# Repacked modulation weights: whole-unit loads for the first modulation stage, packed row loads for the later ones, and a new issue order in the prologue

A Trainium2 kernel in Tile, reviewed for correctness before it was run.

## The reference

~~~python
import jax
import jax.numpy as jnp
from jax import lax
import numpy as np
D_MODEL = 1024
BATCH = 1
SEQ = 512
DEPTH = 2
GRID_W = 64
CTX_LEN = 256
N_GROUPS = 4
GROUP_W = D_MODEL // N_GROUPS
MIX_W = N_GROUPS * GROUP_W
GLA_HEADS = 4
GLA_DK = GROUP_W // (2 * GLA_HEADS)
GLA_DV = GROUP_W // GLA_HEADS
GLA_RANK = 16
GLA_GATE_NORMALIZER = 16.0
GLA_LOG_DECAY_MIN = -1.0
GLA_CHUNK = 64
POOL_WINDOWS = (2, 4, 8, 16)
POOL_CH = GROUP_W // len(POOL_WINDOWS)
SGU_CHUNK = 128
SGU_HEADS = 4
SGU_HD = GROUP_W // SGU_HEADS
CONV_WIDTH = 31
FFN_HIDDEN = 2816
FFN_CONV = 3
GLA_QK = GLA_HEADS * GLA_DK
COLS_A = 2 * GLA_QK + 2 * GROUP_W + 2 * GLA_RANK
COLS_B = GROUP_W
COLS_C = 2 * GROUP_W
COLS_D = 2 * GROUP_W
IN_COLS = COLS_A + COLS_B + COLS_C + COLS_D
MIX_SPLITS = (COLS_A, COLS_A + COLS_B, COLS_A + COLS_B + COLS_C)
GLA_SPLITS = (GLA_QK, 2 * GLA_QK, 2 * GLA_QK + GROUP_W, 2 * GLA_QK + 2 * GROUP_W,
              2 * GLA_QK + 2 * GROUP_W + GLA_RANK)
ALPHA = (2 * DEPTH) ** 0.25
BETA = (8 * DEPTH) ** -0.25
EPS = 1e-6
kernel_name = 'hybrid_parallel_mixer_dit_block'
def _norm(x):
    x32 = x.astype(jnp.float32)
    mu = jnp.mean(x32, axis=-1, keepdims=True)
    var = jnp.mean(jnp.square(x32 - mu), axis=-1, keepdims=True)
    return ((x32 - mu) * lax.rsqrt(var + EPS)).astype(x.dtype)
def layer_norm(x, w, b):
    return _norm(x) * w + b
def modulate(x, shift, scale):
    return _norm(x) * (1 + scale) + shift
def split_heads(t, h):
    b, l, _ = t.shape
    return t.reshape(b, l, h, -1).transpose(0, 2, 1, 3)
def merge_heads(t):
    b, h, l, d = t.shape
    return t.transpose(0, 2, 1, 3).reshape(b, l, h * d)
def _to_chunks(t):
    b, h, l, d = t.shape
    return t.reshape(b, h, l // GLA_CHUNK, GLA_CHUNK, d)
def gla_chunk_summaries(k, v, g):
    cum = jnp.cumsum(g, axis=3)
    cum_last = cum[:, :, :, -1, :]
    k_dec = k * jnp.exp(cum_last[:, :, :, None, :] - cum)
    kv = jnp.einsum('bhncd,bhnce->bhnde', k_dec, v)
    return cum, kv, jnp.exp(cum_last)
def gla_chunk_states(kv, decay, s0):
    def step(s, inp):
        kv_n, dec_n = inp
        return dec_n[..., None] * s + kv_n, s
    s_fin, s_start = lax.scan(step, s0, (jnp.moveaxis(kv, 2, 0), jnp.moveaxis(decay, 2, 0)))
    return jnp.moveaxis(s_start, 0, 2), s_fin
def gla_scan(q, k, v, g, s0):
    b, h, l, dv = v.shape
    q, k, v, g = (_to_chunks(t) for t in (q, k, v, g))
    cum, kv, decay = gla_chunk_summaries(k, v, g)
    s_start, s_fin = gla_chunk_states(kv, decay, s0)
    q_in = q * jnp.exp(cum)
    k_in = k * jnp.exp(-cum)
    tri = jnp.tril(jnp.ones((GLA_CHUNK, GLA_CHUNK), dtype=bool))
    a = jnp.where(tri, jnp.einsum('bhncd,bhnsd->bhncs', q_in, k_in), 0.0)
    o = jnp.einsum('bhncs,bhnse->bhnce', a, v) + jnp.einsum('bhncd,bhnde->bhnce', q_in, s_start)
    return o.reshape(b, h, l, dv), s_fin
def gla_final_state(k, v, g, s0):
    _, kv, decay = gla_chunk_summaries(_to_chunks(k), _to_chunks(v), _to_chunks(g))
    _, s_fin = gla_chunk_states(kv, decay, s0)
    return s_fin
def gla_log_decay(z_low, w_up, b_up):
    logit = z_low @ w_up + b_up
    return jnp.maximum(jax.nn.log_sigmoid(logit) / GLA_GATE_NORMALIZER, GLA_LOG_DECAY_MIN)
def gla_mixer(za_lat, za_ctx, w_gate, b_gate, norm_w, with_ctx_out):
    def prep(za):
        q, k, v, r, low_f, low_b = jnp.split(za.astype(jnp.float32), GLA_SPLITS, axis=-1)
        q = split_heads(q, GLA_HEADS) * GLA_DK ** -0.5
        k = split_heads(k, GLA_HEADS)
        v = split_heads(v, GLA_HEADS)
        g_f = split_heads(gla_log_decay(low_f, w_gate[0], b_gate[0]), GLA_HEADS)
        g_b = split_heads(gla_log_decay(low_b, w_gate[1], b_gate[1]), GLA_HEADS)
        return q, k, v, r, g_f, g_b
    def readout(o, r, dtype):
        o = o * lax.rsqrt(jnp.mean(jnp.square(o), axis=-1, keepdims=True) + EPS)
        return (merge_heads(o) * norm_w * jax.nn.silu(r)).astype(dtype)
    flip = lambda t: jnp.flip(t, axis=2)
    s0 = jnp.zeros((za_ctx.shape[0], GLA_HEADS, GLA_DK, GLA_DV), jnp.float32)
    qc, kc, vc, rc, gfc, gbc = prep(za_ctx)
    if with_ctx_out:
        oc_f, s_f = gla_scan(qc, kc, vc, gfc, s0)
        oc_b, s_b = gla_scan(flip(qc), flip(kc), flip(vc), flip(gbc), s0)
        y_ctx = readout(oc_f + flip(oc_b), rc, za_ctx.dtype)
    else:
        s_f = gla_final_state(kc, vc, gfc, s0)
        s_b = gla_final_state(flip(kc), flip(vc), flip(gbc), s0)
        y_ctx = None
    q, k, v, r, g_f, g_b = prep(za_lat)
    o_f, _ = gla_scan(q, k, v, g_f, s_f)
    o_b, _ = gla_scan(flip(q), flip(k), flip(v), flip(g_b), s_b)
    return readout(o_f + flip(o_b), r, za_lat.dtype), y_ctx
def pool_mixer(zb, pool_w, pool_scale):
    b, l, _ = zb.shape
    x32 = zb.astype(jnp.float32)
    cs = jnp.concatenate([jnp.zeros((b, 1, GROUP_W), jnp.float32), jnp.cumsum(x32, axis=1)], axis=1)
    t = jnp.arange(l)
    outs = []
    for gi, w in enumerate(POOL_WINDOWS):
        lo = jnp.clip(t - w // 2, 0, l)
        hi = jnp.clip(t + w - w // 2, 0, l)
        sl = slice(gi * POOL_CH, (gi + 1) * POOL_CH)
        mean = (cs[:, hi, sl] - cs[:, lo, sl]) / (hi - lo).astype(jnp.float32)[None, :, None]
        outs.append(mean - x32[:, :, sl])
    y = jnp.stack(outs, axis=2).astype(zb.dtype)
    y = jnp.einsum('blgc,gcd->blgd', y, pool_w).reshape(b, l, GROUP_W)
    return y * pool_scale
def sgu_mixer(zc, sgu_w, sgu_b, ln_w, ln_b):
    z = jax.nn.gelu(zc)
    u, v = jnp.split(z, 2, axis=-1)
    v = layer_norm(v, ln_w, ln_b)
    b, l, _ = v.shape
    vh = v.reshape(b, l // SGU_CHUNK, SGU_CHUNK, SGU_HEADS, SGU_HD)
    s = jnp.einsum('hts,bnshd->bnthd', sgu_w, vh) + sgu_b.T[:, :, None]
    return u * s.reshape(b, l, GROUP_W)
def conv_module(zd, conv_w, conv_b, ln_w, ln_b):
    a, g = jnp.split(zd, 2, axis=-1)
    y = a * jax.nn.sigmoid(g)
    y = lax.conv_general_dilated(y, conv_w[:, None, :], window_strides=(1,),
                                 padding=[(CONV_WIDTH // 2, CONV_WIDTH // 2)],
                                 dimension_numbers=('NWC', 'WIO', 'NWC'),
                                 feature_group_count=GROUP_W) + conv_b
    return jax.nn.silu(layer_norm(y, ln_w, ln_b))
def conv_ffn(h, w_up, conv_w, w_down, rows, width):
    b, l, _ = h.shape
    u = (h @ w_up).reshape(b, rows, width, 2 * FFN_HIDDEN)
    u = lax.conv_general_dilated(u, conv_w[:, :, None, :], window_strides=(1, 1), padding='SAME',
                                 dimension_numbers=('NHWC', 'HWIO', 'NHWC'),
                                 feature_group_count=2 * FFN_HIDDEN)
    a, g = jnp.split(u.reshape(b, l, 2 * FFN_HIDDEN), 2, axis=-1)
    return (jax.nn.silu(g) * a) @ w_down
def token_mixer(h_lat, h_ctx, w_in, gla_w_gate, gla_b_gate, gla_norm_w, pool_w, pool_scale,
                sgu_w, sgu_b, sgu_ln_w, sgu_ln_b, cm_conv_w, cm_conv_b, cm_ln_w, cm_ln_b, w_out,
                with_ctx_out):
    def other_groups(z):
        _, zb, zc, zd = jnp.split(z, MIX_SPLITS, axis=-1)
        return [pool_mixer(zb, pool_w, pool_scale),
                sgu_mixer(zc, sgu_w, sgu_b, sgu_ln_w, sgu_ln_b),
                conv_module(zd, cm_conv_w, cm_conv_b, cm_ln_w, cm_ln_b)]
    z_lat = h_lat @ w_in
    z_ctx = h_ctx @ (w_in if with_ctx_out else w_in[:, :COLS_A])
    ya_lat, ya_ctx = gla_mixer(z_lat[..., :COLS_A], z_ctx[..., :COLS_A],
                               gla_w_gate, gla_b_gate, gla_norm_w, with_ctx_out)
    y_lat = jnp.concatenate([ya_lat] + other_groups(z_lat), axis=-1) @ w_out
    y_ctx = (jnp.concatenate([ya_ctx] + other_groups(z_ctx), axis=-1) @ w_out) if with_ctx_out else None
    return y_lat, y_ctx
def setup_inputs(seed: int = 0) -> dict:
    key = jax.random.key(seed)
    ks = jax.random.split(key, 26)
    def nrm(k, shape, scale):
        return jax.random.normal(k, shape, jnp.float32) * scale
    return {
        'x': nrm(ks[0], (BATCH, SEQ, D_MODEL), 1.0),
        'c': nrm(ks[1], (BATCH, D_MODEL), 1.0),
        'ctx': nrm(ks[2], (BATCH, CTX_LEN, D_MODEL), 1.0),
        'c_ctx': nrm(ks[3], (D_MODEL,), 1.0),
        'w_mod': nrm(ks[4], (DEPTH, D_MODEL, 6 * D_MODEL), 0.5 * D_MODEL ** -0.5),
        'b_mod': nrm(ks[5], (DEPTH, 6 * D_MODEL), 0.02),
        'w_in': nrm(ks[6], (DEPTH, D_MODEL, IN_COLS), D_MODEL ** -0.5),
        'gla_w_gate': nrm(ks[7], (DEPTH, 2, GLA_RANK, GLA_QK), GLA_RANK ** -0.5),
        'gla_b_gate': nrm(ks[8], (DEPTH, 2, GLA_QK), 0.02),
        'gla_norm_w': 1.0 + nrm(ks[9], (DEPTH, GROUP_W), 0.02),
        'pool_w': nrm(ks[10], (DEPTH, len(POOL_WINDOWS), POOL_CH, POOL_CH), POOL_CH ** -0.5),
        'pool_scale': 1.0 + nrm(ks[11], (DEPTH, GROUP_W), 0.02),
        'sgu_w': nrm(ks[12], (DEPTH, SGU_HEADS, SGU_CHUNK, SGU_CHUNK), SGU_CHUNK ** -0.5),
        'sgu_b': 1.0 + nrm(ks[13], (DEPTH, SGU_HEADS, SGU_CHUNK), 0.02),
        'sgu_ln_w': 1.0 + nrm(ks[14], (DEPTH, GROUP_W), 0.02),
        'sgu_ln_b': nrm(ks[15], (DEPTH, GROUP_W), 0.02),
        'cm_conv_w': nrm(ks[16], (DEPTH, CONV_WIDTH, GROUP_W), CONV_WIDTH ** -0.5),
        'cm_conv_b': nrm(ks[17], (DEPTH, GROUP_W), 0.02),
        'cm_ln_w': 1.0 + nrm(ks[18], (DEPTH, GROUP_W), 0.02),
        'cm_ln_b': nrm(ks[19], (DEPTH, GROUP_W), 0.02),
        'w_out': nrm(ks[20], (DEPTH, MIX_W, D_MODEL), BETA * MIX_W ** -0.5),
        'ffn_w_up': nrm(ks[21], (DEPTH, D_MODEL, 2 * FFN_HIDDEN), D_MODEL ** -0.5),
        'ffn_conv_w': nrm(ks[22], (DEPTH, FFN_CONV, FFN_CONV, 2 * FFN_HIDDEN), 1.0 / FFN_CONV),
        'ffn_w_down': nrm(ks[23], (DEPTH, FFN_HIDDEN, D_MODEL), BETA * FFN_HIDDEN ** -0.5),
        'post_ln_w': 1.0 + nrm(ks[24], (DEPTH, 2, D_MODEL), 0.02),
        'post_ln_b': nrm(ks[25], (DEPTH, 2, D_MODEL), 0.02),
    }
def reference(x, c, ctx, c_ctx, w_mod, b_mod, w_in, gla_w_gate, gla_b_gate, gla_norm_w,
              pool_w, pool_scale, sgu_w, sgu_b, sgu_ln_w, sgu_ln_b, cm_conv_w, cm_conv_b,
              cm_ln_w, cm_ln_b, w_out, ffn_w_up, ffn_conv_w, ffn_w_down, post_ln_w, post_ln_b):
    rows = x.shape[1] // GRID_W
    ctx_len = ctx.shape[1]
    sc = jax.nn.silu(c)
    sc_ctx = jax.nn.silu(c_ctx)
    for l in range(DEPTH):
        with_ctx_out = l < DEPTH - 1
        m_lat = jnp.split((sc @ w_mod[l] + b_mod[l])[:, None, :], 6, axis=-1)
        m_ctx = jnp.split(sc_ctx @ w_mod[l] + b_mod[l], 6, axis=-1)
        h_lat = modulate(x, m_lat[0], m_lat[1])
        h_ctx = modulate(ctx, m_ctx[0], m_ctx[1])
        y_lat, y_ctx = token_mixer(h_lat, h_ctx, w_in[l], gla_w_gate[l], gla_b_gate[l], gla_norm_w[l],
                                   pool_w[l], pool_scale[l], sgu_w[l], sgu_b[l], sgu_ln_w[l], sgu_ln_b[l],
                                   cm_conv_w[l], cm_conv_b[l], cm_ln_w[l], cm_ln_b[l], w_out[l],
                                   with_ctx_out)
        x = layer_norm(ALPHA * x + m_lat[2] * y_lat, post_ln_w[l, 0], post_ln_b[l, 0])
        h_lat = modulate(x, m_lat[3], m_lat[4])
        f_lat = conv_ffn(h_lat, ffn_w_up[l], ffn_conv_w[l], ffn_w_down[l], rows, GRID_W)
        x = layer_norm(ALPHA * x + m_lat[5] * f_lat, post_ln_w[l, 1], post_ln_b[l, 1])
        if with_ctx_out:
            ctx = layer_norm(ALPHA * ctx + m_ctx[2] * y_ctx, post_ln_w[l, 0], post_ln_b[l, 0])
            h_ctx = modulate(ctx, m_ctx[3], m_ctx[4])
            f_ctx = conv_ffn(h_ctx, ffn_w_up[l], ffn_conv_w[l], ffn_w_down[l], 1, ctx_len)
            ctx = layer_norm(ALPHA * ctx + m_ctx[5] * f_ctx, post_ln_w[l, 1], post_ln_b[l, 1])
    return x
_first_inputs = setup_inputs
def setup_inputs(seed=0):
    import zlib
    import numpy as np
    out = dict(_first_inputs(seed))
    spreads = {}
    factors = {'ctx': 8.0,
     'c_ctx': 8.0,
     'b_mod': 4.72,
     'gla_w_gate': 6.51,
     'gla_b_gate': 36.557,
     'gla_norm_w': 63.386,
     'pool_scale': 44.22,
     'sgu_b': 57.786,
     'sgu_ln_w': 61.458,
     'sgu_ln_b': 58.725,
     'cm_conv_b': 8.0,
     'cm_ln_w': 63.173,
     'cm_ln_b': 60.224}
    for name, (base, spread) in spreads.items():
        noise = np.random.default_rng([zlib.crc32(name.encode()), seed]).standard_normal(out[name].shape)
        drawn = base * np.exp(spread * noise) if base else spread * noise
        out[name] = jnp.asarray(drawn.astype(out[name].dtype))
    for name, factor in factors.items():
        out[name] = (out[name] * factor).astype(out[name].dtype)
    return out
_narrow_inputs = setup_inputs
def setup_inputs(seed=0):
    out = dict(_narrow_inputs(seed))
    wider = {'gla_norm_w': 4.34,
     'pool_scale': 4.35,
     'sgu_b': 4.39,
     'sgu_ln_w': 4.35,
     'sgu_ln_b': 4.36,
     'cm_ln_w': 4.2,
     'cm_ln_b': 4.09}
    for name, times in wider.items():
        mean = out[name].mean()
        out[name] = (mean + times * (out[name] - mean)).astype(out[name].dtype)
    return out
_drawn_inputs = setup_inputs
def setup_inputs(seed=0):
    import zlib
    import numpy as np
    out = dict(_drawn_inputs(seed))
    spreads = {}
    factors = {}
    for name, (base, spread) in spreads.items():
        noise = np.random.default_rng([zlib.crc32(name.encode()), seed]).standard_normal(out[name].shape)
        drawn = base * np.exp(spread * noise) if base else spread * noise
        out[name] = jnp.asarray(drawn.astype(out[name].dtype))
    for name, factor in factors.items():
        out[name] = (out[name] * factor).astype(out[name].dtype)
    return out
~~~

## The kernel before

This version passed the check below.

Parts that the change does not touch are left out, as marked.

~~~python
from contextlib import ExitStack
import numpy as np
import concourse.bass as bass
import concourse.tile as tile
from concourse import mybir
from concourse._compat import with_exitstack
F32 = mybir.dt.float32
F32R = mybir.dt.float32r
I32 = mybir.dt.int32
AF = mybir.ActivationFunctionType
ALU = mybir.AluOpType
AX = mybir.AxisListType
PSUM = bass.MemoryType.PSUM
DRAM = bass.MemoryType.DRAM
D = 1024
KT = 8
LAT = 512
CTX = 256
TOK = LAT + CTX
NT = TOK // 128
DEPTH = 2
HID = 2816
NF = HID // 128
ALPHA = (2 * DEPTH) ** 0.25
EPS = 1e-6
QSCALE = 32 ** -0.5
ZPAD = 8
ZW = ZPAD + LAT + 2 * ZPAD + CTX + ZPAD
CPAD = 15
CW = CPAD + LAT + 2 * CPAD + CTX + CPAD
COUT = CW - 2 * CPAD
CCTX = LAT + 2 * CPAD
CONSTS = [("tri_f", 128), ("tri_b", 128), ("str_f", 128), ("str_b", 128),
          ("msk_f", 64), ("msk_b", 64), ("ones", 64), ("hm", 4), ("sel8", 8), ("iedge", 32), ("iw", 2), ("bmT", 64), ("sel", 4), ("bgT", 16), ("ident", 128)]
MIXW = [("sgu_b", 256), ("sgu_lnw", 2), ("sgu_lnb", 2), ("gla_n", 2), ("sgu_wT", 512),
# ... lines 36 to 42 left out
CO, NCONST = offsets(CONSTS)
MO, NMIX = offsets(MIXW)
KORD = (0, 1, 6, 7, 2, 3, 4, 5)
PAIRS = ((0, 1), (3, 4), (2, 5))
@with_exitstack
def kernel_body(
    ctx: ExitStack,
    tc: tile.TileContext,
    xin: bass.AP,
    cT: bass.AP,
    crow: bass.AP,
    wmod: bass.AP,
    wmodT: bass.AP,
    bmod: bass.AP,
    w_feat: bass.AP,
    w_tokA: bass.AP,
    w_tokB: bass.AP,
    w_out: bass.AP,
    w_up: bass.AP,
    w_down: bass.AP,
    mixw: bass.AP,
    convw: bass.AP,
    post_w: bass.AP,
    post_b: bass.AP,
    consts: bass.AP,
    out: bass.AP,
):
    nc = tc.nc
    V, S, G, PE = nc.vector, nc.scalar, nc.gpsimd, nc.tensor
    base = ctx.enter_context(tc.tile_pool(name="base", bufs=1))
    hpool = ctx.enter_context(tc.tile_pool(name="hpool", bufs=1))
    wst = ctx.enter_context(tc.tile_pool(name="wst", bufs=3))
    whi = ctx.enter_context(tc.tile_pool(name="whi", bufs=4))
    wlo = ctx.enter_context(tc.tile_pool(name="wlo", bufs=4))
    tiny = ctx.enter_context(tc.tile_pool(name="tiny", bufs=4))
    dram = ctx.enter_context(tc.tile_pool(name="dram", bufs=1, space=DRAM))
    pbank = [ctx.enter_context(tc.tile_pool(name=f"pb{i}", bufs=1, space=PSUM)) for i in range(8)]
    ring = {}
    def rings(**kw):
        for n, r in kw.items():
            ring[n] = [r, 0]
    def bank(name, pool="big"):
        if isinstance(pool, int):
            i = pool
        else:
            r, c = ring[pool]
            i = r[c % len(r)]
            ring[pool][1] += 1
        return pbank[i].tile([128, 512], F32, tag=f"pb{i}", name=name)
    cst = base.tile([128, NCONST], F32, name="cst")
    C = {n: cst[:, a:b] for n, (a, b) in CO.items()}
    ident = C["ident"]
    mskf = base.tile([128, 64], I32, name="mskf")
    mskb = base.tile([128, 64], I32, name="mskb")
    nhalf = base.tile([128, 8], F32, name="nhalf")
    V.memset(nhalf, -0.5)
    cvw = base.tile([128, DEPTH, 2 * NF, 9], F32, name="cvw")
    hl = [hpool.tile([128, LAT], F32R, name=f"hl{k}") for k in range(KT)]
    ll = [hpool.tile([128, LAT], F32R, name=f"ll{k}") for k in range(KT)]
    hc = [hpool.tile([128, CTX], F32R, name=f"hc{k}") for k in range(KT)]
    lc = [hpool.tile([128, CTX], F32R, name=f"lc{k}") for k in range(KT)]
# ... lines 104 to 113 left out
    def load_st(src, n):
        st = wst.tile([128, 1024], F32, tag="st", name="st")
        dst = st[:, :n]
        if len(src.shape) == 3:
            dst = dst.rearrange("p (a c) -> p a c", a=src.shape[1])
        nc.sync.dma_start(out=dst, in_=src)
        return st
    def load_w(src, n, lo_eng=None, st=None):
        st = st or load_st(src, n)
        hi = whi.tile([128, 1024], F32R, tag="hi", name="hi")
        lo = wlo.tile([128, 1024], F32R, tag="lo", name="lo")
# ... lines 125 to 131 left out
    def mm3(ps, wh, wl, xh, xl, first, last, w_stationary=True):
        if w_stationary:
            PE.matmul(ps, wh, xh, start=first, stop=False)
            PE.matmul(ps, wh, xl, start=False, stop=False)
            PE.matmul(ps, wl, xh, start=False, stop=last)
        else:
            PE.matmul(ps, xh, wh, start=first, stop=False)
            PE.matmul(ps, xh, wl, start=False, stop=False)
            PE.matmul(ps, xl, wh, start=False, stop=last)
    def rstd(var, n, name, mul=1.0, pool=tiny):
        r = pool.tile([128, n], F32, tag=name, name=name, bufs=3)
# ... lines 143 to 145 left out
    def normalize(dst, src, name, pool=tiny):
        n = len(src)
        mv = pool.tile([128, n, 2], F32, tag=f"bmv_{name}0", name=f"bmv_{name}", bufs=2)
        for i, x in enumerate(src):
            w = x.shape[-1]
            nb = (w + 511) // 512
            st = pool.tile([128, 2, 6], F32, tag=f"bst_{name}", name=f"bst_{name}", bufs=2)
            for j in range(nb):
                V.bn_stats(out=st[:, j, :], in_=x[:, j * 512:min(w, (j + 1) * 512)])
            V.bn_aggr(out=mv[:, i], in_=st[:, :nb, :])
        r = rstd(mv[:, :n, 1], n, f"rs_{name}", pool=pool)
        for i, x in enumerate(src):
            V.tensor_scalar(out=dst[i], in0=x, scalar1=mv[:, i, 0:1], scalar2=r[:, i:i + 1],
                            op0=ALU.subtract, op1=ALU.mult)
    def stats(x, name):
        st = tiny.tile([128, 2, 6], F32, tag=f"bst_{name}", name=f"bst_{name}", bufs=2)
# ... lines 162 to 164 left out
    def moments(st, name):
        mv = tiny.tile([128, 2], F32, tag=f"bmv_{name}", name=f"bmv_{name}", bufs=2)
        V.bn_aggr(out=mv, in_=st)
        r = rstd(mv[:, 1:2], 1, f"rs_{name}")
        nm = tiny.tile([128, 1], F32, tag=f"nm_{name}", name=f"nm_{name}", bufs=2)
        V.scalar_tensor_tensor(out=nm, in0=mv[:, 0:1], scalar=-1.0, in1=r, op0=ALU.mult, op1=ALU.mult)
        return mv[:, 0:1], r[:, 0:1], nm[:, 0:1]
    scT = base.tile([128, KT, 32], F32, name="scT")
    scr = base.tile([128, KT, 2], F32, name="scr")
    V.memset(scT, 0.0)
    nc.sync.dma_start(out=scr, in_=cT)
    S.activation(out=scT[:, :, 0:2], in_=scr, func=AF.Silu)
    modT = {}
    behind = [None]
    gates_d = {}
    def mod_units(l, pi, ms, ring=None, na=4, pool="md"):
        ring = ring or ms
        m = base.tile([128, 2, KT, 2], F32, name=f"modT{l}{pi}")
        modT[l, pi] = m
        def close(k, ps):
            row = ms.tile([128, 128], F32, tag="row", name="row", bufs=2)
            S.activation(out=row, in_=ps[:, :128], func=AF.Copy)
            PE.matmul(ps[:, 128:132], row, C["sel"], start=True, stop=True)
            bo = ((l * 2 + pi) * 2) * KT
            bt = C["bmT"][:, bo:bo + 2 * KT].rearrange("p (i k) -> p i k", i=2)[:, :, k:k + 1]
            V.tensor_tensor(out=m[:, :, k, :], in0=ps[:, 128:132].rearrange("p (i v) -> p i v", i=2),
                            in1=bt.to_broadcast([128, 2, 2]), op=ALU.add)
            V.tensor_scalar(out=m[:, 1, k, :], in0=m[:, 1, k, :], scalar1=1.0, scalar2=None, op0=ALU.add)
        hold = {}
        def step(k, ci, a0, na):
            if ci == 0 and a0 == 0:
                hold["ps"] = bank("md", pool)
            ps, ch = hold["ps"], PAIRS[pi][ci]
            st = ring.tile([128, na, 128], F32, tag="ms", name="ms")
            c0 = ch * D + k * 128
            dma = nc.sync.dma_start(out=st, in_=wmod[l, a0 * 128:(a0 + na) * 128, c0:c0 + 128].rearrange(
                "(a p) c -> p a c", p=128))
            if (l, pi) == (0, 0):
                behind[0] = dma.ins if hasattr(dma, "ins") else dma
            for a in range(a0, a0 + na):
                r = 32 * (2 * ci + a % 2)
                PE.matmul(ps[r:r + 32, :128], scT[:, a, :], st[:, a - a0, :], start=(a < 2), stop=(a >= KT - 2))
            if ci == 1 and a0 + na == KT:
                close(k, ps)
        return [lambda k=k, ci=ci, a0=a0: step(k, ci, a0, na)
                for k in range(KT) for ci in range(2) for a0 in range(0, KT, na)]
    def row_units(l, pi, ms):
        hold = {}
        def step(c0, k):
            if c0 == 0 and k == 0:
                hold["ps"] = bank("mg", "md")
            ps = hold["ps"]
            st = ms.tile([128, 4, 256], F32, tag="ms", name="ms")
            for i in range(2):
                o = PAIRS[pi][i] * D + c0
                nc.sync.dma_start(out=st[:, 2 * i:2 * i + 2, :], in_=wmod[l, k * 128:(k + 1) * 128, o:o + D // 2 + 256]
                                  .rearrange("p (a c) -> p a c", c=256)[:, ::2, :])
            for j in range(4):
                PE.matmul(ps[32 * j:32 * j + 32, c0:c0 + 256], scT[:, k, :], st[:, j, :],
                          start=(k == 0), stop=(k == KT - 1))
            if c0 == 0 or k < KT - 1:
                return
            mr = ms.tile([128, 512], F32, tag="mr", name="mr", bufs=1)
            if pi == 2:
                nc.sync.dma_start(out=mr, in_=bmod[l])
                V.tensor_tensor(out=mr, in0=ps, in1=mr, op=ALU.add)
                g = dram.tile([4, 2, 512], F32, name=f"gates{l}")
                for j in range(4):
                    nc.sync.dma_start(out=g[j], in_=mr[32 * j:32 * j + 2, :])
                gates_d[l] = g
                return
            m = modT[l, pi]
            S.activation(out=mr, in_=ps, func=AF.Copy)
            for c in range(4):
                PE.matmul(ps[:, c * 8:c * 8 + 8], mr[:, c * 128:(c + 1) * 128], C["sel8"], start=True, stop=True)
            bo = ((l * 2 + pi) * 2) * KT
            bt = C["bmT"][:, bo:bo + 2 * KT].rearrange("p (i k) -> p i k", i=2)
            for c in range(4):
# ... lines 243 to 246 left out
        if pi < 2:
            modT[l, pi] = base.tile([128, 2, KT, 2], F32, name=f"modT{l}{pi}")
        return [lambda c0=c0, k=k: step(c0, k) for c0 in (0, 256) for k in range(KT)]
    def dot_units(l, ms):
        sc = ms.tile([128, D], F32, name="scB", bufs=1)
        nc.sync.dma_start(out=sc, in_=crow[0].partition_broadcast(128))
        S.activation(out=sc, in_=sc, func=AF.Silu)
        ga = ms.tile([128, 2, KT], F32, name="ga", bufs=1)
        m = base.tile([128, 2, KT, 2], F32, name=f"modT{l}1")
        modT[l, 1] = m
        def dot(ch, k, dst):
            st = ms.tile([128, D], F32, tag="ms", name="ms")
            nc.sync.dma_start(out=st, in_=wmodT[ch, k])
            V.scalar_tensor_tensor(out=st, in0=st, scalar=1.0, in1=sc, op0=ALU.mult, op1=ALU.mult, accum_out=dst)
        def gate(i, k):
# ... lines 262 to 264 left out
            V.tensor_tensor(out=ga, in0=ga, in1=C["bgT"].rearrange("p (i k) -> p i k", i=2), op=ALU.add)
            pt = bank("gaT", "md")
            PE.transpose(pt[:16, :128], ga.rearrange("p i k -> p (i k)"), ident)
            gr = ms.tile([16, 128], F32, name="gr", bufs=1)
            S.activation(out=gr, in_=pt[:16, :128], func=AF.Copy)
            g = dram.tile([16, 128], F32, name=f"gates{l}")
            nc.sync.dma_start(out=g, in_=gr)
            gates_d[l] = g.rearrange("(i h c) p -> (i h) (c p)", i=2, h=2).unsqueeze(1)
        def feat(i, k):
# ... lines 274 to 279 left out
            V.tensor_scalar(out=m[:, 1, :, 0], in0=m[:, 1, :, 0], scalar1=1.0, scalar2=None, op0=ALU.add)
        return [lambda f=f, i=i, k=k: f(i, k) for f in (gate, feat) for i in range(2) for k in range(KT)]
    queue = []
    def fill(n):
        with tc.issue_after(behind[0]):
            for _ in range(min(n, len(queue))):
                queue.pop(0)()
    def to_hT(xh, t0, m, work, bufs=2):
        v = 0 if t0 < 4 else 1
        n = len(xh)
        for kk in range(0, KT, 2):
            pt = bank(f"xT{t0}{kk}", "sm")
            for k in (kk, kk + 1):
                for i in range(n):
                    o = (k - kk) * 256 + i * 128
                    PE.transpose(pt[:, o:o + 128], xh[i][:, k * 128:(k + 1) * 128], ident)
            for k in (kk, kk + 1):
                src = pt[:, (k - kk) * 256:(k - kk) * 256 + n * 128]
                ht = work.tile([128, 256], F32, tag="ht", name="ht", bufs=bufs)
# ... lines 299 to 307 left out
    def src_x(l, t):
        if l == 0:
            return xin[t * 128:(t + 1) * 128, :]
        return xd[t]
    def post_ln(l, i, grp, ps, work, gates, w, b, xsrc, done):
        z = {}
        for t in grp:
            z[t] = work.tile([128, D], F32, tag="z", name="z", bufs=3 if i else 4)
            nc.sync.dma_start(out=z[t], in_=xsrc(t))
            g = gates(t)
            for h in range(2):
                s = slice(h * 512, (h + 1) * 512)
                V.tensor_tensor(out=ps[t][h], in0=ps[t][h], in1=g[:, s], op=ALU.mult)
                V.scalar_tensor_tensor(out=z[t][:, s], in0=z[t][:, s], scalar=ALPHA, in1=ps[t][h],
                                       op0=ALU.mult, op1=ALU.add)
        return norms(l, i, grp, z, work, w, b, done)
    def norms(l, i, grp, z, work, w, b, done):
        pend = []
        for t in grp:
# ... lines 327 to 335 left out
            d = dram.tile([128, D], F32, name=f"x{l}_{i}_{t}")
            nc.sync.dma_start(out=d, in_=z[t])
            xd[t] = d
            xh = work.tile([128, D], F32, tag="xh", name="xh", bufs=2 if i else 3)
# ... lines 340 to 343 left out
            pend.append((t, xh))
            if len(pend) == 2 or t in (3, grp[-1]):
                to_hT([x for _, x in pend], pend[0][0], done, work, 2 if i else 4)
                pend = []
            yield
    def ln_consts(l, i, work):
        w = work.tile([128, D], F32, tag="w", name="lnw", bufs=1)
        b = work.tile([128, D], F32, tag="b", name="lnb", bufs=1)
        nc.sync.dma_start(out=w, in_=post_w[l, i].partition_broadcast(128))
        nc.sync.dma_start(out=b, in_=post_b[l, i].partition_broadcast(128))
        return w, b
    def gate_get(l, i, work):
        have = {}
        def get(t):
            v = 0 if t < 4 else 1
            if have.get("v") != v:
                g = work.tile([128, D], F32, tag="g", name="g", bufs=1)
                for h in range(2):
                    nc.sync.dma_start(out=g[:, h * 512:(h + 1) * 512],
                                      in_=gates_d[l][2 * i + h, v].partition_broadcast(128))
                have.update(v=v, g=g)
            return have["g"]
        return get
    def stagger(ks, grp, n):
        ks = list(ks)
        if ks[:-n]:
            yield ks[:-n], grp
        for t in grp:
            yield ks[-n:], (t,)
    def mixers(l, ms=None, pre=()):
# ... lines 374 to 379 left out
        keep = es.enter_context(tc.tile_pool(name=f"keep{l}", bufs=1))
        mx = es.enter_context(tc.tile_pool(name=f"mx{l}", bufs=1))
        def slot(name, w=TOK, pool=None):
            return (pool or mx).tile([128, w], F32, name=name)
        mw = keep.tile([128, NMIX], F32, name="mw")
        nc.sync.dma_start(out=mw, in_=mixw[l])
        M = {n: mw[:, a:b] for n, (a, b) in MO.items()}
        cmw5 = keep.tile([128, 62], F32, name="cmw5")
        V.tensor_scalar(out=cmw5, in0=M["cmw"], scalar1=0.5, scalar2=None, op0=ALU.mult)
        half = keep.tile([128, 3, 2], F32, name="half")
        for i, n in enumerate(("gla_n", "cmlnw", "cmlnb")):
            V.tensor_scalar(out=half[:, i], in0=M[n], scalar1=0.5, scalar2=None, op0=ALU.mult)
        def feat_halves(ids):
            ws = [load_w(w_feat[l, i], D) for i in ids]
            ps = [bank(f"fl{i}") for i in ids]
            for c0, c1 in ((0, 256), (256, 512)):
                for (hi, lo), pl in zip(ws, ps):
                    for k in range(KT):
                        w = slice(k * 128, (k + 1) * 128)
                        mm3(pl[:, c0:c1], hi[:, w], lo[:, w], hl[k][:, c0:c1], ll[k][:, c0:c1], k == 0, k == KT - 1)
            return [(pl, None) for pl in ps]
        def feat(i, ctx_too):
            hi, lo = load_w(w_feat[l, i], D)
            fill(3)
            pl = bank(f"fl{i}")
# ... lines 405 to 438 left out
        g = mx.tile([128, NT, 256], F32, name="g")
# ... lines 440 to 461 left out
        lowt = mx.tile([128, NT, 32], F32, name="lowt")
        v_ = mx.tile([128, NT, 256], F32, name="v")
# ... lines 464 to 530 left out
        Sst = mx.tile([128, 2, 64, 12], F32, name="Sst")
# ... lines 532 to 556 left out
        sgb = keep.tile([128, 2, 128], F32, name="sgb")
# ... lines 558 to 565 left out
        af = mx.tile([128, 4, 64], F32, name="af")
        bf = mx.tile([128, 4, 64], F32, name="bf")
        V.memset(af, 0.0)
        V.memset(bf, 0.0)
        A = g.rearrange("p t (h e) -> p t h e", h=4)
        for t in order_t:
            ap = bank("A", "sm")
            for d in range(2):
                qb = mx.tile([128, 4, 128], F32, tag="qb", name="qb", bufs=2)
# ... lines 575 to 586 left out
        ss = mx.tile([128, NT, 4], F32, name="ss")
        o_ = [ki[i // 3][:, (i % 3) * 256:(i % 3) * 256 + 256] for i in range(NT)]
        for t in order_t:
            po = bank("o", "sm")
            for c in range(2):
# ... lines 592 to 594 left out
                for d in range(2):
# ... lines 596 to 598 left out
                    sb = mx.tile([128, 4, 64], F32, tag="sb", name="sb", bufs=2)
# ... lines 600 to 608 left out
            sq = mx.tile([128, 256], F32, tag="sq", name="sq", bufs=1)
# ... lines 610 to 651 left out
        r_ = mx.tile([128, NT, 256], F32, name="r")
        vg = mx.tile([128, NT, 256], F32, name="vg")
# ... lines 654 to 669 left out
        for t0 in order_t[::2]:
# ... lines 671 to 676 left out
            yn = keep.tile([128, 2, 256], F32, tag="yn", name="yn", bufs=1)
# ... lines 678 to 690 left out
        for t0 in order_t[::2]:
            rs = rstd(ss[:, t0:t0 + 2].rearrange("p a b -> p (a b)"), 8, "rsg", 1.0 / 64.0, mx)
            yr = mx.tile([128, 2, 256], F32, tag="yr", name="yr")
# ... lines 694 to 737 left out
    def out_proj(l, groups, pb):
        with tc.tile_pool(name=f"ln1_{l}", bufs=2) as work, \
                tc.tile_pool(name=f"wo{l}", bufs=1, side="right") as wres:
            rings(sm=[6, 7] if l else [0, 1])
            ws = {}
            for i, k in enumerate(KORD):
                src = w_out[l, k * 128:(k + 1) * 128, :]
                if i < 2:
                    ws[k] = load_w(src, D)
                    continue
                st = load_st(src, D)
                hi = wres.tile([128, D], F32R, name=f"wh{k}")
                lo = wres.tile([128, D], F32R, name=f"wl{k}")
                S.activation(out=hi, in_=st, func=AF.Copy)
                sub_lo(V if k % 2 else G, lo, st, hi)
                ws[k] = (hi, lo)
            w, b = ln_consts(l, 0, work)
            gates = gate_get(l, 0, work)
            for grp in groups:
                ps = {t: (bank("y0", pb[t][0]), bank("y1", pb[t][1])) for t in grp}
                for ks, tiles in stagger(KORD, grp, KT):
                    for k in ks:
                        hi, lo = ws[k]
                        for t in tiles:
                            xh, xl = hcol(k, t)
                            for h in range(2):
                                s = slice(h * 512, (h + 1) * 512)
                                mm3(ps[t][h], hi[:, s], lo[:, s], xh, xl, k == KORD[0], k == KORD[-1], False)
                for _ in post_ln(l, 0, grp, ps, work, gates, w, b, lambda t: src_x(l, t), modT[l, 1]):
                    pass
    def ffn_up(l, gT, conv):
        full = l == 0
        n = TOK if full else LAT
        def mm(ps, wt, xh, xl):
            hi, lo = wt
            for k in range(KT):
                w = slice(k * 128, (k + 1) * 128)
                mm3(ps, hi[:, w], lo[:, w], xh[k], xl[k], k == 0, k == KT - 1)
        def part(x, c0, c1):
            return [t[:, c0:c1] for t in x]
        def taps(ct, pl, pc):
            a = conv.tile([128, n], F32, tag="acc", name="acc", bufs=5)
# ... lines 780 to 786 left out
            for tap in (1, 7, 3, 5, 0, 2, 6, 8):
                dr, dc = tap // 3 - 1, tap % 3 - 1
                r0, r1 = max(0, -dr), 8 - max(0, dr)
                c0, c1 = max(0, -dc), 64 - max(0, dc)
                dst, src = av[:, r0:r1, c0:c1], u[:, r0 + dr:r1 + dr, c0 + dc:c1 + dc]
                if tap == 1 and not full:
                    p = conv.tile([128, 448], F32, tag="side", name="side", bufs=5)
# ... lines 794 to 797 left out
            if full:
                for tap in (3, 5):
                    dc = tap - 4
                    c0, c1 = max(0, -dc), CTX - max(0, dc)
                    steps.append((a[:, LAT + c0:LAT + c1], pc[:, c0 + dc:c1 + dc], cw[:, tap:tap + 1]))
            return a, steps, side
        def finish(i, pa, pg):
# ... lines 805 to 812 left out
        def load(ct):
            wt = load_w(w_up[l, ct], D)
            fill(2)
            return wt
# ... lines 817 to 820 left out
        def ctx_part(j):
            for i in (2 * j, 2 * j + 1):
                pcs[i] = bank("uc", "sm")
                mm(pcs[i][:, :CTX], wts[i], hc, lc)
        for c0, c1 in ((0, 256), (256, 512)):
            for wt, pl in zip(wts, pls):
                mm(pl[:, c0:c1], wt, part(hl, c0, c1), part(ll, c0, c1))
            if full and c0 == 0:
                ctx_part(0)
        for j in range(2):
            if full and j:
                ctx_part(j)
            finish(j, (pls[2 * j], pcs[2 * j]), (pls[2 * j + 1], pcs[2 * j + 1]))
        for i in range(2, NF):
            p = []
            for ct in (i, NF + i):
# ... lines 837 to 839 left out
                if full:
                    pc = bank("uc", "sm")
                    mm(pc[:, :CTX], wt, hc, lc)
                p.append((pl, pc))
            finish(i, *p)
        fill(99)
    def ffn_down(l, gT, gs, groups, pb):
        with tc.tile_pool(name=f"ln2_{l}", bufs=2) as work:
            rings(sm=[6, 7])
            w, b = ln_consts(l, 1, work)
            gates = gate_get(l, 1, work)
            late = iter(())
            for grp in groups:
                ps = {t: (bank("f0", pb[t][0]), bank("f1", pb[t][1])) for t in grp}
                ops = {}
                for ks, tiles in stagger(range(NF), grp, 2):
                    for k in ks:
                        if k not in ops:
                            hi, lo = load_w(w_down[l, k * 128:(k + 1) * 128, :], D, V if k % 2 else G)
                            parts = {}
                            for t in grp[::2]:
                                src = gT[k][:, t * 128:(t + 2) * 128]
                                gh = gs.tile([128, 256], F32R, tag="gh", name="gh")
                                glo = gs.tile([128, 256], F32R, tag="gl", name="gl")
# ... lines 864 to 869 left out
                        for t in tiles:
                            for h in range(2):
                                s = slice(h * 512, (h + 1) * 512)
                                mm3(ps[t][h], hi[:, s], lo[:, s], *parts[t], k == 0, k == NF - 1, False)
                        if k % 2 and tiles == grp:
                            next(late, None)
                for _ in late:
                    pass
                late = post_ln(l, 1, grp, ps, work, gates, w, b, lambda t: xd[t], modT[l + 1, 0])
            for _ in late:
                pass
    def ffn_down_last(l, gT, pb):
        tiles = range(4)
        with tc.tile_pool(name="ln2_last", bufs=1) as work, tc.tile_pool(name="gs_last", bufs=8) as gs:
            w, b = ln_consts(l, 1, work)
            g = gate_get(l, 1, work)(0)
            z, st = {}, {}
            def finish(t):
# ... lines 888 to 896 left out
                for c in (c, slice(0, 768)):
                    nc.sync.dma_start(out=out[t * 128:(t + 1) * 128, c], in_=x[:, c])
            for t in tiles:
                z[t] = work.tile([128, D], F32, name=f"z{t}")
                nc.sync.dma_start(out=z[t], in_=xd[t])
                st[t] = work.tile([128, 2, 6], F32, name=f"zst{t}")
            for h in range(2):
# ... lines 904 to 906 left out
                def mm(k, t):
                    if k not in ops:
                        if k % 2 == 0:
                            src = w_down[l, k * 128:(k + 2) * 128, s].rearrange("(a p) c -> p a c", p=128)
                            ops["w"] = load_w(src, D)
                        hi, lo = (x[:, (k % 2) * 512:(k % 2) * 512 + 512] for x in ops["w"])
                        gh = gs.tile([128, LAT], F32R, tag="gh", name="gh")
                        gl = gs.tile([128, LAT], F32R, tag="gl", name="gl")
# ... lines 915 to 927 left out
                                           op0=ALU.mult, op1=ALU.add)
                    V.bn_stats(out=st[t][:, h, :], in_=z[t][:, s])
                    if h == 0:
                        continue
                    if t:
                        finish(t - 1)
            finish(3)
    rings(big=[2, 3, 4, 5, 0, 1], sm=[6, 7])
    with tc.tile_pool(name="msA", bufs=2) as ms:
        with tc.tile_pool(name="in0", bufs=1) as work, tc.tile_pool(name="ms0", bufs=11) as work_ms:
            xT = [work.tile([128, TOK], F32, name=f"xT{k}") for k in range(KT)]
            units = mod_units(0, 0, ms, work_ms, KT, "sm")
            for t0, n in ((0, 4), (4, 2)):
                xt = [work.tile([128, D], F32, name=f"x{t0 + i}") for i in range(n)]
                for i in range(n):
                    nc.sync.dma_start(out=xt[i], in_=xin[(t0 + i) * 128:(t0 + i + 1) * 128, :])
                if t0 == 0:
                    c0 = CO["bmT"][0]
                    nc.sync.dma_start(out=cst[:, c0:], in_=consts[:, c0:])
                for i in range(n):
                    normalize([xt[i]], [xt[i]], "m")
                for k in range(KT):
                    pt = bank("xT")
                    for i in range(n):
                        PE.transpose(pt[:, i * 128:(i + 1) * 128], xt[i][:, k * 128:(k + 1) * 128], ident)
                    S.activation(out=xT[k][:, t0 * 128:(t0 + n) * 128], in_=pt[:, :n * 128], func=AF.Copy)
                if t0 == 0:
                    for u in units[:2]:
                        u()
                    pre = [load_st(w_tokA[0, 0], 576)]
                    nc.sync.dma_start(out=cst[:, :c0], in_=consts[:, :c0])
            for k in range(KT):
                if k:
                    units[2 * k]()
                    units[2 * k + 1]()
                if k in (2, 4):
                    pre.append(load_st(w_tokA[0, k // 2], 576))
                m = modT[0, 0]
                for v, (t0, n) in enumerate(((0, 4), (4, 2))):
                    x = xT[k][:, t0 * 128:(t0 + n) * 128]
                    V.tensor_scalar(out=x, in0=x, scalar1=m[:, 1, k, v:v + 1], scalar2=m[:, 0, k, v:v + 1],
                                    op0=ALU.mult, op1=ALU.add)
                    hi, lo = hcol(k, t0, n)
                    S.activation(out=hi, in_=x, func=AF.Copy)
                    sub_lo(V if k % 2 else G, lo, x, hi)
        V.tensor_copy(out=mskf, in_=C["msk_f"])
        V.tensor_copy(out=mskb, in_=C["msk_b"])
        rings(big=[2, 3, 4, 5], sm=[0, 1, 6], md=[7])
        mixers(0, ms, pre)
    for l in range(DEPTH):
        if l:
            rings(big=[4, 5, 0, 1], sm=[6, 7, 2, 3])
            mixers(l)
        if l == 0:
# ... lines 982 to 984 left out
        with tc.tile_pool(name=f"gT{l}", bufs=1, side="right") as gp, \
                tc.tile_pool(name=f"gs{l}", bufs=3, side="right") as gs:
            gT = [gp.tile([128, TOK if l == 0 else LAT], F32, name=f"gT{i}") for i in range(NF)]
            with ExitStack() as es:
                conv = es.enter_context(tc.tile_pool(name=f"conv{l}", bufs=2))
                if l + 1 < DEPTH:
                    ms = es.enter_context(tc.tile_pool(name="msB", bufs=3))
                    rows, dots = row_units(l + 1, 0, ms), dot_units(l + 1, ms)
                    for i in range(8):
                        queue.extend(dots[4 * i:4 * i + 4] + rows[2 * i:2 * i + 2])
                if l == 0:
                    rings(sm=[0, 1], big=[2, 3, 4, 5, 6], md=[7])
                else:
                    rings(big=[2, 3, 0, 5, 1, 4])
# ... lines 999 to 1001 left out
            else:
                ffn_down_last(l, gT, [(0, 1), (5, 4), (6, 2), (7, 3)])
def _prepare(x, c, ctx, c_ctx, w_mod, b_mod, w_in, gla_w_gate, gla_b_gate, gla_norm_w, pool_w, pool_scale,
             sgu_w, sgu_b, sgu_ln_w, sgu_ln_b, cm_conv_w, cm_conv_b, cm_ln_w, cm_ln_b, w_out, ffn_w_up,
             ffn_conv_w, ffn_w_down, post_ln_w, post_ln_b):
    z = np.zeros
    a = {}
    a["xin"] = np.concatenate([x[0], ctx[0]], 0)
    a["cT"] = np.stack([c[0], c_ctx], -1).reshape(KT, 128, 2).transpose(1, 0, 2)
    a["wmod"] = w_mod
    a["crow"] = c
    a["wmodT"] = w_mod[1].reshape(D, 6, KT, 128).transpose(1, 2, 3, 0)[[2, 5, 3, 4]]
    bm = z((DEPTH, 128, 512), np.float32)
    for j in range(4):
        o = PAIRS[2][j // 2] * D + (j % 2) * 512
        bm[:, 32 * j:32 * j + 2] = b_mod[:, None, o:o + 512]
    a["bmod"] = bm
    q0, k0, v0, r0, low0, zb0, u0, vc0, ca0, cg0 = 0, 128, 256, 512, 768, 800, 1056, 1312, 1568, 1824
    fcols = [cg0, ca0, cg0 + 128, ca0 + 128, k0, q0, u0, u0 + 128, zb0, zb0 + 128]
    def kmajor(w, n):
        return w.reshape(DEPTH, KT, 128, -1, n).transpose(0, 3, 2, 1, 4).reshape(DEPTH, -1, 128, KT * n)
    a["w_feat"] = np.concatenate([kmajor(w_in[:, :, o:o + 128], 128) for o in fcols], 1)
    def tokw(parts):
        w = np.concatenate([w_in[:, :, s:e] for s, e in parts], -1)
        n = w.shape[-1]
        return w.reshape(DEPTH, KT // 2, 2, 128, n).transpose(0, 1, 3, 2, 4).reshape(DEPTH, KT // 2, 128, 2 * n)
    a["w_tokA"] = tokw([(low0, low0 + 32), (v0, v0 + 256)])
    a["w_tokB"] = tokw([(r0, r0 + 256), (vc0, vc0 + 256)])
    a["w_out"] = w_out
    a["w_up"] = kmajor(ffn_w_up, 128)
    a["w_down"] = ffn_w_down
    mw = z((DEPTH, 128, NMIX), np.float32)
    def put(name, arr):
        s, e = MO[name]
        mw[:, :arr.shape[1], s:e] = arr.reshape(DEPTH, arr.shape[1], e - s)
    def feat(v):
        return v.reshape(DEPTH, -1, 128).transpose(0, 2, 1)
    put("sgu_b", np.repeat(sgu_b.reshape(DEPTH, 2, 2, 1, 128), 64, 3).reshape(DEPTH, 2, 128, 128).transpose(0, 2, 1, 3))
    put("sgu_lnw", feat(sgu_ln_w))
    put("sgu_lnb", feat(sgu_ln_b))
    put("gla_n", feat(gla_norm_w))
    put("sgu_wT", sgu_w.transpose(0, 3, 1, 2))
    pw = z((DEPTH, 128, 2, 128), np.float32)
    for gi in range(4):
        o = 64 * (gi % 2)
        pw[:, o:o + 64, gi // 2, o:o + 64] = pool_w[:, gi]
    put("pool_w", pw)
    gw = z((DEPTH, 64, 256), np.float32)
    for d in range(2):
        gw[:, 16 * d:16 * d + 16, 128 * d:128 * d + 128] = gla_w_gate[:, d]
        gw[:, 32, 128 * d:128 * d + 128] = gla_b_gate[:, d]
    put("gate", gw)
    put("cmw", cm_conv_w.transpose(0, 2, 1).reshape(DEPTH, 2, 128, 31).transpose(0, 2, 1, 3))
    put("cmb", feat(cm_conv_b))
    put("cmlnw", feat(cm_ln_w))
    put("cmlnb", feat(cm_ln_b))
    put("pscale", feat(pool_scale))
    a["mixw"] = mw
    a["convw"] = ffn_conv_w.reshape(DEPTH, 9, 2 * NF, 128).transpose(3, 0, 2, 1)
    a["post_w"] = post_ln_w
    a["post_b"] = post_ln_b
    iedge = z((128, 32), np.float32)
    iw = z((128, 2), np.float32)
    for gi, w in enumerate((2, 4, 8, 16)):
        t = np.r_[0:8, CTX - 8:CTX]
        cnt = np.clip(t + w // 2, 0, CTX) - np.clip(t - w // 2, 0, CTX)
        rows_ = slice(64 * (gi % 2), 64 * (gi % 2) + 64)
        iedge[rows_, (gi // 2) * 16:(gi // 2) * 16 + 16] = w / cnt
        iw[rows_, gi // 2] = 1.0 / w
    cs = z((128, NCONST), np.float32)
    i = np.arange(128)
    same = (i[:, None] // 64) == (i[None, :] // 64)
    t64 = np.arange(64)[None, :]
    cv = {
        "ident": np.eye(128),
        "tri_f": same & (i[:, None] <= i[None, :]),
        "tri_b": same & (i[:, None] >= i[None, :]),
# ... lines 1079 to 1081 left out
        "msk_b": (i[:, None] % 64) >= t64,
        "ones": np.ones((128, 64)),
        "hm": (i[:, None] // 32) == np.arange(4)[None, :],
        "sel": ((i[:, None] // 64) * 2 + i[:, None] % 32 == np.arange(4)[None, :]) & (i[:, None] % 32 < 2),
        "sel8": (i[:, None] // 32 * 2 + i[:, None] % 32 == np.arange(8)[None, :]) & (i[:, None] % 32 < 2),
        "iedge": iedge,
        "iw": iw,
        "bgT": b_mod[1].reshape(6, KT, 128)[[2, 5]].transpose(2, 0, 1).reshape(128, 16),
        "bmT": b_mod.reshape(DEPTH, 6, KT, 128)[:, [0, 1, 3, 4]].transpose(3, 0, 1, 2).reshape(128, 64),
    }
    for n, (s, e) in CO.items():
        cs[:, s:e] = cv[n]
    a["consts"] = cs
    return a
_ORDER = ["xin", "cT", "crow", "wmod", "wmodT", "bmod", "w_feat", "w_tokA", "w_tokB", "w_out", "w_up", "w_down", "mixw", "convw",
          "post_w", "post_b", "consts"]
def kernel(**inputs):
    import concourse.bacc as _bacc
    import concourse.tile as _tile
    from concourse.bass_utils import run_bass_kernel_spmd as _run
    prep = _prepare(**{k: np.asarray(v) for k, v in inputs.items()})
    nc = _bacc.Bacc("TRN2", target_bir_lowering=False, num_devices=1)
    arrays, args = {}, []
    for name in _ORDER:
        arr = np.ascontiguousarray(prep[name])
        arrays[f"in_{name}"] = arr
        args.append(nc.dram_tensor(f"in_{name}", arr.shape, mybir.dt.from_np(arr.dtype), kind="ExternalInput").ap())
    args.append(nc.dram_tensor("out_x", (LAT, D), F32, kind="ExternalOutput").ap())
    with _tile.TileContext(nc, schedule_with_timeline_sim=True) as tc:
        kernel_body(tc, *args)
    r = _run(nc, [arrays], core_ids=[0])
    return r.results[0]["out_x"].reshape(1, LAT, D)
~~~

## The change

The change lays the modulation weights out on the host so that each on-chip load is one contiguous run per partition. `wmod0` serves the first shift/scale pair with one 1 MiB DMA per feature block in place of two strided ones, and `wmodR` serves the row units with one DMA in place of two. The first unit is moved up between the input tile loads, so that its weights arrive early and TensorE has work while the normalisation runs. The staging ring goes from eleven small slots to five larger ones.

~~~diff
--- before.py
+++ after.py
@@ -50,9 +50,10 @@
     tc: tile.TileContext,
     xin: bass.AP,
     cT: bass.AP,
     crow: bass.AP,
-    wmod: bass.AP,
+    wmod0: bass.AP,
+    wmodR: bass.AP,
     wmodT: bass.AP,
     bmod: bass.AP,
     w_feat: bass.AP,
     w_tokA: bass.AP,
@@ -176,10 +177,9 @@
     S.activation(out=scT[:, :, 0:2], in_=scr, func=AF.Silu)
     modT = {}
     behind = [None]
     gates_d = {}
-    def mod_units(l, pi, ms, ring=None, na=4, pool="md"):
-        ring = ring or ms
+    def mod_units(l, pi, ms, ring, pool):
         m = base.tile([128, 2, KT, 2], F32, name=f"modT{l}{pi}")
         modT[l, pi] = m
         def close(k, ps):
             row = ms.tile([128, 128], F32, tag="row", name="row", bufs=2)
@@ -189,37 +189,27 @@
             bt = C["bmT"][:, bo:bo + 2 * KT].rearrange("p (i k) -> p i k", i=2)[:, :, k:k + 1]
             V.tensor_tensor(out=m[:, :, k, :], in0=ps[:, 128:132].rearrange("p (i v) -> p i v", i=2),
                             in1=bt.to_broadcast([128, 2, 2]), op=ALU.add)
             V.tensor_scalar(out=m[:, 1, k, :], in0=m[:, 1, k, :], scalar1=1.0, scalar2=None, op0=ALU.add)
-        hold = {}
-        def step(k, ci, a0, na):
-            if ci == 0 and a0 == 0:
-                hold["ps"] = bank("md", pool)
-            ps, ch = hold["ps"], PAIRS[pi][ci]
-            st = ring.tile([128, na, 128], F32, tag="ms", name="ms")
-            c0 = ch * D + k * 128
-            dma = nc.sync.dma_start(out=st, in_=wmod[l, a0 * 128:(a0 + na) * 128, c0:c0 + 128].rearrange(
-                "(a p) c -> p a c", p=128))
-            if (l, pi) == (0, 0):
-                behind[0] = dma.ins if hasattr(dma, "ins") else dma
-            for a in range(a0, a0 + na):
-                r = 32 * (2 * ci + a % 2)
-                PE.matmul(ps[r:r + 32, :128], scT[:, a, :], st[:, a - a0, :], start=(a < 2), stop=(a >= KT - 2))
-            if ci == 1 and a0 + na == KT:
-                close(k, ps)
-        return [lambda k=k, ci=ci, a0=a0: step(k, ci, a0, na)
-                for k in range(KT) for ci in range(2) for a0 in range(0, KT, na)]
+        def step(k):
+            ps = bank("md", pool)
+            st = ring.tile([128, 2, KT, 128], F32, tag="ms", name="ms")
+            dma = nc.sync.dma_start(out=st, in_=wmod0[k].rearrange("p (i a c) -> p i a c", i=2, a=KT))
+            behind[0] = dma.ins if hasattr(dma, "ins") else dma
+            for a in range(KT):
+                for ci in range(2):
+                    r = 32 * (2 * ci + a % 2)
+                    PE.matmul(ps[r:r + 32, :128], scT[:, a, :], st[:, ci, a, :], start=(a < 2), stop=(a >= KT - 2))
+            close(k, ps)
+        return [lambda k=k: step(k) for k in range(KT)]
     def row_units(l, pi, ms):
         hold = {}
         def step(c0, k):
             if c0 == 0 and k == 0:
                 hold["ps"] = bank("mg", "md")
             ps = hold["ps"]
             st = ms.tile([128, 4, 256], F32, tag="ms", name="ms")
-            for i in range(2):
-                o = PAIRS[pi][i] * D + c0
-                nc.sync.dma_start(out=st[:, 2 * i:2 * i + 2, :], in_=wmod[l, k * 128:(k + 1) * 128, o:o + D // 2 + 256]
-                                  .rearrange("p (a c) -> p a c", c=256)[:, ::2, :])
+            nc.sync.dma_start(out=st, in_=wmodR[2 if l else pi - 1, c0 // 256, k].rearrange("p (j c) -> p j c", j=4))
             for j in range(4):
                 PE.matmul(ps[32 * j:32 * j + 32, c0:c0 + 256], scT[:, k, :], st[:, j, :],
                           start=(k == 0), stop=(k == KT - 1))
             if c0 == 0 or k < KT - 1:
@@ -933,15 +923,17 @@
                         finish(t - 1)
             finish(3)
     rings(big=[2, 3, 4, 5, 0, 1], sm=[6, 7])
     with tc.tile_pool(name="msA", bufs=2) as ms:
-        with tc.tile_pool(name="in0", bufs=1) as work, tc.tile_pool(name="ms0", bufs=11) as work_ms:
+        with tc.tile_pool(name="in0", bufs=1) as work, tc.tile_pool(name="ms0", bufs=5) as work_ms:
             xT = [work.tile([128, TOK], F32, name=f"xT{k}") for k in range(KT)]
-            units = mod_units(0, 0, ms, work_ms, KT, "sm")
+            units = mod_units(0, 0, ms, work_ms, "sm")
             for t0, n in ((0, 4), (4, 2)):
                 xt = [work.tile([128, D], F32, name=f"x{t0 + i}") for i in range(n)]
                 for i in range(n):
                     nc.sync.dma_start(out=xt[i], in_=xin[(t0 + i) * 128:(t0 + i + 1) * 128, :])
+                    if t0 + i == 1:
+                        units[0]()
                 if t0 == 0:
                     c0 = CO["bmT"][0]
                     nc.sync.dma_start(out=cst[:, c0:], in_=consts[:, c0:])
                 for i in range(n):
@@ -951,16 +943,14 @@
                     for i in range(n):
                         PE.transpose(pt[:, i * 128:(i + 1) * 128], xt[i][:, k * 128:(k + 1) * 128], ident)
                     S.activation(out=xT[k][:, t0 * 128:(t0 + n) * 128], in_=pt[:, :n * 128], func=AF.Copy)
                 if t0 == 0:
-                    for u in units[:2]:
-                        u()
+                    units[1]()
                     pre = [load_st(w_tokA[0, 0], 576)]
                     nc.sync.dma_start(out=cst[:, :c0], in_=consts[:, :c0])
             for k in range(KT):
-                if k:
-                    units[2 * k]()
-                    units[2 * k + 1]()
+                if k > 1:
+                    units[k]()
                 if k in (2, 4):
                     pre.append(load_st(w_tokA[0, k // 2], 576))
                 m = modT[0, 0]
                 for v, (t0, n) in enumerate(((0, 4), (4, 2))):
@@ -1007,9 +997,13 @@
     z = np.zeros
     a = {}
     a["xin"] = np.concatenate([x[0], ctx[0]], 0)
     a["cT"] = np.stack([c[0], c_ctx], -1).reshape(KT, 128, 2).transpose(1, 0, 2)
-    a["wmod"] = w_mod
+    w0 = w_mod.reshape(DEPTH, KT, 128, 6, D)
+    a["wmod0"] = (w0[0][:, :, list(PAIRS[0])].reshape(KT, 128, 2, KT, 128).transpose(3, 1, 2, 0, 4)
+                  .reshape(KT, 128, 2 * KT * 128))
+    a["wmodR"] = np.stack([w0[l][:, :, list(PAIRS[pi])].reshape(KT, 128, 2, 2, 2, 256).transpose(4, 0, 1, 2, 3, 5)
+                           .reshape(2, KT, 128, 1024) for l, pi in ((0, 1), (0, 2), (1, 0))])
     a["crow"] = c
     a["wmodT"] = w_mod[1].reshape(D, 6, KT, 128).transpose(1, 2, 3, 0)[[2, 5, 3, 4]]
     bm = z((DEPTH, 128, 512), np.float32)
     for j in range(4):
@@ -1092,9 +1086,9 @@
     for n, (s, e) in CO.items():
         cs[:, s:e] = cv[n]
     a["consts"] = cs
     return a
-_ORDER = ["xin", "cT", "crow", "wmod", "wmodT", "bmod", "w_feat", "w_tokA", "w_tokB", "w_out", "w_up", "w_down", "mixw", "convw",
+_ORDER = ["xin", "cT", "crow", "wmod0", "wmodR", "wmodT", "bmod", "w_feat", "w_tokA", "w_tokB", "w_out", "w_up", "w_down", "mixw", "convw",
           "post_w", "post_b", "consts"]
 def kernel(**inputs):
     import concourse.bacc as _bacc
     import concourse.tile as _tile
~~~

## The check

The check is the build for the chip, then a run in the instruction-level simulator with its race detector on. The run must end, and the outputs must be finite and agree with the reference within bounds. The ways it can end:

A. it passes
B. a data race: two accesses to the same memory (SBUF, PSUM or DRAM) that nothing orders, a PSUM bank conflict among them
C. a semaphore race: a wait that different increments can meet, or an increment or clear that is not ordered with a wait and can change what the wait sees
D. deadlock or hang: instructions wait on each other for ever, whether the build finds the cycle, the simulator stops, or the run times out
E. NaN or inf turns up in an output or on the way
F. wrong values: finite, but they differ from the reference by more than the check allows
G. a read of memory that was never written or still holds another tile's data, or an access out of bounds
H. the build refuses the kernel: no space, an operand or instruction that the hardware rules do not allow, or a check of the builder such as low-precision accumulation
I. the chip stops the program with an error

## The review, before the run

**Order of reads and writes on `cst` (highest risk).** `units[0]()` now runs inside the `xt` load loop, at `if t0 + i == 1:`. `step(0)` issues its DMA and sixteen matmuls, and then calls `close(0, ps)` at once; nothing defers it.

`close` reads two constant slices. One is `C["sel"]`, in `PE.matmul(ps[:, 128:132], row, C["sel"], ...)`. The other is `C["bmT"]`, in the add that fills `m[:, :, k, :]`.

Both lie in `cst[:, c0:]` with `c0 = CO["bmT"][0]`, because CONSTS ends in bmT, sel, bgT, ident. The DMA that writes those columns, `nc.sync.dma_start(out=cst[:, c0:], in_=consts[:, c0:])`, stands after the whole `for i in range(n)` loop. It is therefore traced after `close(0)`. The other half, `cst[:, :c0]`, comes later still.

Dependencies follow the traced order. The matmul on `C["sel"]` finds no earlier writer, so it gets no read-after-write wait. The later DMA is instead ordered behind that read as a write-after-read. No schedule that respects the trace can put the constants there in time.

The old code called `units[:2]` after the `cst[:, c0:]` load, so its `close(0)` was covered. In the new code units 1 to 7 are covered and only unit 0 is not. No shown line writes `cst` earlier, and the two DMAs split the tile exactly, so an earlier load in the omitted lines is unlikely.

At best the bytes are NaN fill. That would spoil `modT[0, 0][:, :, 0, :]`, then `hl[0]` and `hc[0]`, then every projection. Since `cst` has had no first write, the read may also be refused before any NaN spreads.

**`wmod0` layout: safe.** (a, p, i, k, c) transposed by (3,1,2,0,4) gives (k, p, i, a, c). The kernel splits a row as `p (i a c)`, and `st[:, ci, a, :]` is the same block as before.

**`wmodR` layout: safe.** The old load took columns `o..o+256` and `o+512..o+768` for each i. The new axes (i, h, b, c) become (b, k, p, i, h, c), so j = 2i + h and b = `c0 // 256`. The index `2 if l else pi - 1` matches the stack order (0,1), (0,2), (1,0).

**PSUM groups: safe.** The quadrant is `2 * ci + a % 2`. Each quadrant gets four matmuls, the first with `start` (a < 2) and the last with `stop` (a ≥ 6). Four groups are open in one bank, but in four different quadrants. The Trainium skill's PSUM page makes the zero region bank × quadrant, so no start clears another group's bits. `row_units` already interleaves four quadrants this way.

**Staging ring: safe.** A tile is 2·8·128·4 = 8 KiB per partition, and five slots take 40 KiB against 44 KiB before. Eight units pass through five slots, each freed by its own matmuls.

**Unit count: safe.** Unit 0 runs in the load loop, unit 1 after the first transposes, and units 2 to 7 under `if k > 1`. Each runs once, before its `modT` slice is used.

**Banks and `behind`: safe.** The `sm` ring alternates banks 6 and 7, and the transposes use `big`. `behind[0]` is set by every unit before `fill` runs.

**Other users of the old names: probably safe.** `wmod` is gone from the signature and from `_ORDER` together. Omitted callers of `mod_units` cannot be seen, but the row units serve (0,1), (0,2) and (1,0), and `dot_units` serves the other two pairs of layer 1.

The place that deserves the least trust is the call `units[0]()` ahead of the `cst[:, c0:]` load. It should surface as a read of never-written memory; NaN, a build refusal or a scheduling deadlock are other ways the same fault could show.

A 5%, B 1%, C 1%, D 7%, E 16%, F 2%, G 61%, H 6%, I 1%.

Forecast: G

## The result

The version read memory that it had not written, or went out of bounds.

~~~text
RuntimeError: Attempt to read data for sbuf tensor cst_99 (id: 6) accessed memory that's uninitialized
~~~

## The repair

A later version passed the same check. Against the failing version:

~~~diff
--- before.py
+++ after.py
@@ -926,22 +926,21 @@
     with tc.tile_pool(name="msA", bufs=2) as ms:
         with tc.tile_pool(name="in0", bufs=1) as work, tc.tile_pool(name="ms0", bufs=5) as work_ms:
             xT = [work.tile([128, TOK], F32, name=f"xT{k}") for k in range(KT)]
             units = mod_units(0, 0, ms, work_ms, "sm")
             for t0, n in ((0, 4), (4, 2)):
                 xt = [work.tile([128, D], F32, name=f"x{t0 + i}") for i in range(n)]
                 for i in range(n):
                     nc.sync.dma_start(out=xt[i], in_=xin[(t0 + i) * 128:(t0 + i + 1) * 128, :])
                     if t0 + i == 1:
+                        c0 = CO["bmT"][0]
+                        nc.sync.dma_start(out=cst[:, c0:], in_=consts[:, c0:])
                         units[0]()
-                if t0 == 0:
-                    c0 = CO["bmT"][0]
-                    nc.sync.dma_start(out=cst[:, c0:], in_=consts[:, c0:])
                 for i in range(n):
                     normalize([xt[i]], [xt[i]], "m")
                 for k in range(KT):
                     pt = bank("xT")
                     for i in range(n):
                         PE.transpose(pt[:, i * 128:(i + 1) * 128], xt[i][:, k * 128:(k + 1) * 128], ident)
                     S.activation(out=xT[k][:, t0 * 128:(t0 + n) * 128], in_=pt[:, :n * 128], func=AF.Copy)
                 if t0 == 0:
                     units[1]()
~~~

## Why

The fault is one call placed ahead of the load it depends on:

`if t0 + i == 1:`
`    units[0]()`

This condition holds on one pass only: `t0 = 0`, `i = 1`. The second group gives `t0 + i` of 4 and 5. At that point the code has issued the input loads for tiles 0 and 1. No shown line has yet written `cst`.

The call runs all of `step(0)`: the DMA from `wmod0[0]`, sixteen matmuls, then `close(k, ps)` in the same call. `close` copies the first 128 columns of the bank to `row` and issues `PE.matmul(ps[:, 128:132], row, C["sel"], start=True, stop=True)`. Next, a `V.tensor_tensor` adds the slice `bt` of `C["bmT"]`. Both `C["sel"]` and `C["bmT"]` are slices of `cst`.

CONSTS lists bmT, sel, bgT and ident last. The load that fills them is `nc.sync.dma_start(out=cst[:, c0:], in_=consts[:, c0:])` with `c0 = CO["bmT"][0]`. If `offsets` is a running sum (its body is left out), `c0` is 750 and `sel` is columns 814 to 817. In the failing version this DMA stands after the whole `for i in range(n)` loop, so it is traced after `close(0)`.

Tile takes dependencies from the traced order. When the matmul on `C["sel"]` is recorded, the tile has no writer, so no wait for the constants is made. The later DMA touches bytes that an earlier instruction reads, so it is ordered behind that read. The wrong order is thus fixed by the program and is not a matter of timing.

The matmul then reads bytes never written, and the tool stops with "Attempt to read data for sbuf tensor cst_99 (id: 6) accessed memory that's uninitialized". The message names the tensor and not the instruction. Of the two reads in `close(0)`, the matmul on `sel` must come first, because the add takes the matmul's output `ps[:, 128:132]` as an input.

The old code called `units[:2]` after this DMA, so the same `close` was covered. Units 1 to 7 are covered in the failing version too.

The repair moves two lines, `c0 = CO["bmT"][0]` and the `cst[:, c0:]` DMA, to just before `units[0]()`. The matmul and the add now have a writer before them, and Tile makes both wait for it. That cures the fault: the real constants are in place when they are read, with no fill that merely marks the memory as written. Taking out the old `if t0 == 0:` block is the other half of the move. The load still runs once, and `c0` is still set before `cst[:, :c0]` uses it.

The repair touches nothing else. The new layouts `wmod0` and `wmodR`, the five-slot `ms0` pool, and the changed `mod_units` and `row_units` stand unchanged in the version that passed, so none of them was a second fault that this check finds.

What moving the constants load ahead of input tiles 2 and 3 costs in time is not shown.

## On a chip

Yes, by the code: the constants DMA is ordered after the read, so a chip would compute block 0 of `modT[0, 0]` from whatever SBUF held there, and that block feeds `hl[0]` and `hc[0]` and so every projection that sums over them. The values would be wrong with no error from this read, unless the bytes happened to hold the same constants already. This rests on the code and was not run on a chip; nothing shown says what SBUF holds when a kernel starts.

## The review in hindsight

The review named the cause and the letter. The deciding step was to follow `units[0]()` through to its end instead of treating it as an early weight load: "`step(0)` issues its DMA and sixteen matmuls, and then calls `close(0, ps)` at once; nothing defers it."

It then listed the constants that `close` reads, found their columns from the order of CONSTS, and set the trace position of `cst[:, c0:]` against the call. The observation that the later DMA becomes a write-after-read settled that no schedule could rescue the read.

It also checked whether another line might have filled `cst` earlier, and noted that the two DMAs split the tile exactly. The areas it cleared (layouts, PSUM quadrants, ring, unit count) are unchanged in the version that passed. No real flaw shows.

## What to carry to other kernels

When a change moves a call earlier, list everything the call reads through to its last instruction, including small constants used by a helper at its end, and find the line that writes each. Tile orders a read behind the writes of its bytes traced before it; a load of the same bytes traced later is placed after the read and cannot help it. Where one constant tile is filled by several DMAs, work out which DMA covers the columns in use and compare its place with the first reader's.
